# A change to a kernel

A Trainium2 kernel in raw Bass. Each change is traced through the code before it is run; then its result is given, and at the end why.

## The inputs

From the reference program:

~~~python
D_MODEL = 2048
BATCH = 1
SEQ = 256
DEPTH = 1
DEC_BATCH = 8
DEC_SEQ = 1
PAST_LEN = 1024
PAGE_SIZE = 128
N_HEADS = 8
HEAD_DIM = 64
V_DIM = 2 * HEAD_DIM
ATTN_QK = N_HEADS * 2 * HEAD_DIM
ATTN_WIDTH = N_HEADS * V_DIM
D_CONV = 1024
CONV_WIDTH = 3
D_FF = 5632
ROPE_THETA = 500000.0
ROT_DIM = HEAD_DIM // 4
Q_BLOCK = 128
LN_EPS = 1e-5
NEG_INF = -1e30
DEEPNORM_ALPHA = (2.0 * DEPTH) ** 0.25
DEEPNORM_BETA = (8.0 * DEPTH) ** -0.25
SPLIT_SIZES = (ATTN_QK, ATTN_QK, ATTN_WIDTH, D_CONV, D_CONV, D_CONV, D_MODEL, D_MODEL)
SPLIT_OFFSETS = [int(o) for o in np.cumsum(SPLIT_SIZES)[:-1]]
D_IN = int(sum(SPLIT_SIZES))
kernel_name = 'hybrid_diffattn_shortconv_macaron_deepnorm_step'
_drawn_inputs = setup_inputs
def setup_inputs(seed: int = 0) -> dict:
    key = jax.random.key(seed)
    ks = jax.random.split(key, 24)
    n_pages = PAST_LEN // PAGE_SIZE
    n_used = DEC_BATCH * n_pages
    n_pool = n_used + (n_used + 3) // 4
    def nrm(k, shape, scale):
        return jax.random.normal(k, shape, jnp.float32) * scale
    return {
        'x_prompt': nrm(ks[0], (BATCH, SEQ, D_MODEL), 1.0),
        'x_sample': nrm(ks[1], (DEC_BATCH, DEC_SEQ, D_MODEL), 1.0),
        'cache_k': nrm(ks[2], (DEPTH, n_pool, PAGE_SIZE, N_HEADS, V_DIM), 1.0),
        'cache_v': nrm(ks[3], (DEPTH, n_pool, PAGE_SIZE, N_HEADS, V_DIM), 1.0),
        'state_conv': nrm(ks[4], (DEPTH, DEC_BATCH, CONV_WIDTH - 1, D_CONV), 1.0),
        'page_table': jax.random.permutation(ks[5], n_pool)[:n_used].reshape(DEC_BATCH, n_pages).astype(jnp.int32),
        'ln_g': 1.0 + nrm(ks[6], (DEPTH, 3, D_MODEL), 0.02),
        'ln_b': nrm(ks[7], (DEPTH, 3, D_MODEL), 0.02),
        'ffn1_w_gate': nrm(ks[8], (DEPTH, D_MODEL, D_FF), D_MODEL ** -0.5),
        'ffn1_w_up': nrm(ks[9], (DEPTH, D_MODEL, D_FF), D_MODEL ** -0.5),
        'ffn1_w_down': nrm(ks[10], (DEPTH, D_FF, D_MODEL), D_FF ** -0.5 * DEEPNORM_BETA),
        'w_in': nrm(ks[11], (DEPTH, D_MODEL, D_IN), D_MODEL ** -0.5),
        'conv_w': nrm(ks[12], (DEPTH, CONV_WIDTH, D_CONV), CONV_WIDTH ** -0.5),
        'lambda_q1': nrm(ks[13], (DEPTH, HEAD_DIM), 0.1),
        'lambda_k1': nrm(ks[14], (DEPTH, HEAD_DIM), 0.1),
        'lambda_q2': nrm(ks[15], (DEPTH, HEAD_DIM), 0.1),
        'lambda_k2': nrm(ks[16], (DEPTH, HEAD_DIM), 0.1),
        'subln_g': 1.0 + nrm(ks[17], (DEPTH, V_DIM), 0.02),
        'w_attn_out': nrm(ks[18], (DEPTH, ATTN_WIDTH, D_MODEL), ATTN_WIDTH ** -0.5 * DEEPNORM_BETA),
        'w_conv_out': nrm(ks[19], (DEPTH, D_CONV, D_MODEL), D_CONV ** -0.5 * DEEPNORM_BETA),
        'w_o': nrm(ks[20], (DEPTH, D_MODEL, D_MODEL), D_MODEL ** -0.5 * DEEPNORM_BETA),
        'ffn2_w_gate': nrm(ks[21], (DEPTH, D_MODEL, D_FF), D_MODEL ** -0.5),
        'ffn2_w_up': nrm(ks[22], (DEPTH, D_MODEL, D_FF), D_MODEL ** -0.5),
        'ffn2_w_down': nrm(ks[23], (DEPTH, D_FF, D_MODEL), D_FF ** -0.5 * DEEPNORM_BETA),
    }
def setup_inputs(seed=0):
    import zlib
    import numpy as np
    out = dict(_drawn_inputs(seed))
    spreads = {}
    factors = {'lambda_q1': 7.841, 'lambda_k1': 8.0, 'lambda_q2': 7.725, 'lambda_k2': 8.0, 'subln_g': 8.0}
    for name, (base, spread) in spreads.items():
        noise = np.random.default_rng([zlib.crc32(name.encode()), seed]).standard_normal(out[name].shape)
        drawn = base * np.exp(spread * noise) if base else spread * noise
        out[name] = __import__('jax').numpy.asarray(drawn.astype(out[name].dtype))
    for name, factor in factors.items():
        out[name] = (out[name] * factor).astype(out[name].dtype)
    return out
~~~

## The kernel

This version passes the check below. Parts that the changes do not touch are left out, as marked.

~~~python
import itertools
from contextlib import ExitStack, contextmanager
import numpy as np
import concourse.bass as bass
from concourse import mybir
ALU = mybir.AluOpType
ACT = mybir.ActivationFunctionType
F32 = mybir.dt.float32
F32R = mybir.dt.float32r
I32 = mybir.dt.int32
AX = mybir.AxisListType.X
P = 128
D = 2048
T = 256
B = 8
N = T + B
F = 5632
HEADS, HD, VD = 8, 64, 128
DC = 1024
PAGE, PAGES = 128, 8
DT, FT, AT = D // P, F // P, DC // P
KC, MC = 2, 4
RING = 4
LEAD = 3
WARM = 8
WC = MC * P
ALPHA = 2.0 ** 0.25
# ... lines 28 to 40 stand in the diff
NEG = -1e30
ROT = 8
SLOTS = PAGES + 1
PT = 2
PAGE_SLOTS = 9
SEQS = 4
GROUPS = B // SEQS
HEAD_STATS = 22
LATE = DT - MC
# ... lines 50 to 56 left out
    def add(self, by=1):
# ... lines 58 to 84 left out
def program(nc, a, out):
    with ExitStack() as ctx:
# ... lines 87 to 98 left out
        TILE = N * 4
# ... lines 100 to 117 left out
        y_norm = shifted("y_norm", [P, DT, N], F32, x_at + DT * TILE)
# ... lines 119 to 122 left out
        ident = at("ident", [P, P])
        ones = at("ones", [P, P])
# ... lines 125 to 135 left out
        shift = at("shift", [P, N])
        mean_at = top
        mean = at("mean", [P, N])
        mean_sq = at("mean_sq", [P, N])
        rstd = at("rstd", [P, N])
# ... lines 141 to 151 left out
        EVEN, ODD, EARLY = RAW + 6, LATE // 2 * (RAW + 6) + 40, 3328
        NEXT, LOW, PAIR = RAW + 62, 640, 1296
# ... lines 154 to 158 left out
        def raw_tile(t, lo, cols):
            if t < LATE:
                first = 2 * PAIR + EARLY * lo + ODD * (t % 2) + EVEN * (t // 2)
            else:
                pair, k = divmod(t - LATE, KC)
                first = PAIR * pair + LOW * lo + NEXT * k
            return raw[:, first:first + cols]
        def early_columns(lo):
            first = 2 * PAIR + EARLY * lo
# ... lines 168 to 239 left out
        ps = ctx.enter_context(nc.psum_tensor("ps", [P, 8, 512], F32))
# ... lines 241 to 262 left out
        dve_step = sem("dve_step")
# ... lines 264 to 272 left out
        ln_mean = sem("ln_mean")
        ln_mean_sq = sem("ln_mean_sq")
        ln_inverse = sem("ln_inverse")
        ln_spread = sem("ln_spread")
        ln_centred = sem("ln_centred")
        pe_centred = sem("pe_centred")
        ln_spread_copied = sem("ln_spread_copied")
# ... lines 280 to 283 left out
        y_from_act = sem("y_from_act")
        y_from_dve = sem("y_from_dve")
        y_from_pool = sem("y_from_pool")
        ln_mean_copied = sem("ln_mean_copied")
# ... lines 288 to 355 left out
        y_stored = sem("y_stored")
# ... lines 357 to 381 left out
        SOFTMAX = [K_MULT[PAGES_K // 2 - 1] + 2, K_MULT[-1] + 2]
# ... lines 383 to 407 left out
        def _(sp):
            n = Count()
            def chunk(w, k0, col):
                sp.wait_ge(w_lo_ready, n.add())
                s = (n.n - 1) % RING
                src = w[k0 * P:(k0 + KC) * P, bass.ds(col, WC)].rearrange("(k p) n -> p k n", p=P)
                sp.dma_start(w_raw[:, s], src).then_inc(w_landed[s], 16)
            def x_pair(i):
                two = slice(KC * i, KC * (i + 1))
                sp.dma_start(y_norm[:, two], a["x_t"][:, two]).then_inc(x_in[i], 16)
# ... lines 418 to 445 left out
            def page_numbers(order, first, count):
                return nc.values_load_multi_w_load_instructions(
                    page_ids[0:1, order, first:first + count], engines=[mybir.EngineType.SP],
                    min_val=0, max_val=a["cache_k"].shape[1] - 1)[1]
            def page(cache, number, i):
                slot = i % PAGE_SLOTS
                sp.dma_start(kv_ring[:, slot], cache[0, bass.ds(number, 1)].rearrange("a k h e -> (a k) (h e)")
                             ).then_inc(kv_landed[slot], 16)
            numbers = {}
            def pages(x):
                for i, (_, kind, n_) in enumerate(PAGE_ORDER):
                    if PAGE_LOAD[i] != x:
                        continue
                    if i == 0:
                        sp.wait_ge(page_ids_in, 32)
                        sp.wait_ge(ln_mean, 1)
# ... lines 462 to 464 left out
                    if i >= PAGE_SLOTS:
                        _, was, m = PAGE_ORDER[i - PAGE_SLOTS]
                        if was == "k":
                            sp.wait_ge(k_free, m + 1)
                        else:
                            sp.wait_ge(v_free, m // SEQS + 1)
# ... lines 471 to 474 left out
                    chunk(a["w_in"][0], KC * c, p * WC)
                    pages((p - 2) * K_CH + c)
            x = 0
            for _, _, w, col, chunks in PANELS:
                for c in range(chunks):
                    chunk(a[w][0], KC * c, col)
                    pages(x)
                    x += 1
# ... lines 483 to 499 stand in the diff
        def _(pool):
            nc.gpsimd.memset(ones[:], 1.0).then_inc(made, 1)
            nc.gpsimd.memset(ident[:], 0.0).then_inc(made, 1)
            nc.gpsimd.memset(eps[:, 0:1], LN_EPS / ALPHA ** 2).then_inc(made, 1)
            nc.gpsimd.memset(eps[:, 1:2], LN_EPS).then_inc(made, 1)
            nc.gpsimd.memset(pick[:], 0.0).then_inc(made, 1)
            pool.wait_ge(made, 5)
            nc.gpsimd.affine_select(out=ident[:], in_=ident[:], compare_op=ALU.not_equal, fill=1.0, base=0,
                                    pattern=[[-1, P]], channel_multiplier=1).then_inc(made, 1)
            for g in range(GROUPS):
                for part in range(2):
                    if part == 1:
                        pool.wait_ge(made, 7 + 2 * g)
                    nc.gpsimd.affine_select(out=pick[:, g], in_=pick[:, g], compare_op=ALU.not_equal, fill=1.0,
                                            base=-(2 * g + part) * HEADS, pattern=[[-1, HEADS], [-P // SEQS, SEQS]],
# ... lines 515 to 523 left out
            def query(b):
                pool.dma_start(q_bcast[:, b % SEQS], q_scratch[b:b + 1].broadcast_to([P, DC])
                               ).then_inc(qb_landed[b % SEQS], 16)
            def gather_rotated(z):
                for half, c in itertools.product(range(2), range(2)):
                    first = c * HD + half * ROT
                    pool.dma_start(rot[c * HD:(c + 1) * HD, half], z[first:first + ROT, :, 0:T]).then_inc(rot_in, 16)
            def put_back(k, z):
                pool.wait_ge(roped, k)
                for half, c in itertools.product(range(2), range(2)):
                    first = c * HD + half * ROT
                    pool.dma_start(z[first:first + ROT, :, 0:T], rot[c * HD:(c + 1) * HD, half]).then_inc(rot_back, 16)
# ... lines 536 to 554 left out
            pool.wait_ge(ln_mean_copied, 1)
            for i in POOL_CENTRES:
                two = y[:, KC * i:KC * (i + 1)]
                nc.gpsimd.tensor_tensor(two, two, mean[:].rearrange("p (a n) -> p a n", a=1).broadcast_to([P, KC, N]),
                                        ALU.add).then_inc(ln_centred, 1)
            for t in POOL_SHIFTS:
                pool.wait_ge(ln_scaled, (NORMS - 1) * DT + KC * (t // KC + 1))
                nc.gpsimd.tensor_scalar(y_norm[:, t], y_norm[:, t], ln_g[:, NORMS - 1, t:t + 1], ln_b[:, NORMS - 1, t:t + 1],
                                        ALU.mult, ALU.add).then_inc(y_from_pool, 1)
        @block.tensor
        def _(pe):
# ... lines 566 to 579 left out
            def panel_chunk(banks, hi, lo, c, chunks, ready=None, first_bank=None, last_bank=None, by_tile=True):
                pe.wait_ge(w_lo_ready, n.add() + RING)
                s = (n.n - 1) % RING
                if c == 0 and ready is not None:
                    for k in range(KC):
                        pe.wait_ge(*ready(k))
                        for m in range(MC):
                            if k == 0:
                                bank_free(banks, m, first_bank, last_bank)
                            mm = products(banks, s, m, k, hi, lo, k, False)
                    mm.then_inc(w_used, 1)
# ... lines 591 to 593 left out
                if c < chunks - 1 or not by_tile:
                    for k, m in itertools.product(range(KC), range(MC)):
# ... lines 596 to 598 left out
                        mm = products(banks, s, m, k, hi, lo, c * KC + k, last)
                        if last and m < MC - 1:
                            mm.then_inc(tile_done, 1)
                    mm.then_inc(w_used, 1)
                    return
                for m in range(MC):
                    for k in range(KC):
                        kt = c * KC + k
                        mm = products(banks, s, m, k, hi, lo, kt, kt == chunks * KC - 1)
                    mm.then_inc(w_used if m == MC - 1 else tile_done, 1)
# ... lines 609 to 615 left out
            def side_by_side(hi, lo, chunks, ready):
# ... lines 617 to 629 left out
                for k in range(KC):
                    for s in range(1 - k, 2):
# ... lines 632 to 636 left out
                        for m in range(MC):
                            if k == 0:
                                bank_free(s, m, None, None)
                            mm = products(s, s, m, k, hi, lo, k, False)
                        if k == KC - 1:
                            mm.then_inc(w_used, 1)
# ... lines 643 to 645 left out
            def panel_by_tile(banks, hi, lo, chunks):
# ... lines 647 to 652 left out
                for m in range(MC):
                    for c, s in zip((chunks - 2, chunks - 1), slots):
                        for k in range(KC):
                            kt = c * KC + k
                            mm = products(banks, s, m, k, hi, lo, kt, kt == chunks * KC - 1)
                        if m == MC - 1:
                            mm.then_inc(w_used, 1)
                        elif c == chunks - 1:
                            mm.then_inc(tile_done, 1)
# ... lines 662 to 670 left out
            def first_panels(k):
                for banks, c in itertools.product(range(2), range(K_CH)):
# ... lines 673 to 677 left out
                    for m in range(MC):
# ... lines 679 to 681 left out
                        for kk in range(KC):
# ... lines 683 to 687 left out
                            mm = nc.tensor.matmul(acc, wl, hi, start=False, stop=(kt == DT - 1))
                        if m == MC - 1:
                            mm.then_inc(w_used, 1)
                        elif c == K_CH - 1:
                            mm.then_inc(tile_done, 1)
# ... lines 693 to 710 left out
            def all_features(bank, x, start, stop):
                return nc.tensor.matmul(ps[:, bank, 0:N], ones[:], x, start=start, stop=stop)
            def by_block(bank, x, start, stop):
                for j in range(BLOCKS):
                    mm = nc.tensor.matmul(ps[QUARTER * j:QUARTER * (j + 1), bank, 0:BLOCK], ones[:, 0:QUARTER],
                                          x[:, BLOCK * j:BLOCK * (j + 1)], start=start, stop=stop, skip_group_check=True)
                return mm
            def out_and_norm(k, hi, lo, chunks, ready=None):
# ... lines 719 to 732 left out
                by_block(2, y_norm[:, DT - 2], True, False)
                all_features(0, one_sum[:], True, False)
                pe.wait_ge(out_of[1], uses[1](MC))
                by_block(1, y[:, DT - 1], False, True).then_inc(ln_sums, 1)
                pe.wait_ge(ln_partial, 2 * k)
                by_block(2, sq_sum[:], False, False)
                pe.wait_ge(ln_squared, 7 * k)
                by_block(2, y_norm[:, DT - 1], False, True).then_inc(ln_sums, 1)
                all_features(0, y[:, DT - 1], False, True).then_inc(ln_mean, 1)
                def keep(i, a):
                    nc.tensor.matmul(ps[:, CENTRE_BANKS[i % 2][a], 0:N], ident[:], y[:, KC * PE_CENTRES[i] + a],
                                     start=True, stop=False)
                def less_mean(i):
# ... lines 746 to 762 stand in the diff
                    for a in range(KC):
                        keep(i, a)
                    less_mean(i)
            def to_tokens(z, j, bank):
                for t in range(AT):
                    mm = nc.tensor.transpose(ps[:, bank + t // 4, (t % 4) * P:(t % 4 + 1) * P],
                                             z[:, t, j * P:(j + 1) * P], ident[:])
                mm.then_inc(turned, 1)
            def to_rows():
                nc.tensor.transpose(ps[0:ROWS, 4, 0:P], s_cols[:], ident[:]).then_inc(turned, 1)
            pe.sem_inc(w_used, RING)
            for banks in range(2):
                pe.sem_inc(out_of[banks], MC)
            pe.wait_ge(made, 1)
            for _ in range(WARM):
                nc.tensor.matmul(ps[:, 2 * MC - 1, 0:P], ones[:], ones[:], start=True, stop=True)
            ffn(1, 0, 1)
            first_panels(1)
            def prompt_scores(h):
# ... lines 782 to 786 left out
                if h > NORMED[0][-1]:
                    pe.wait_ge(o_turned, sum(h > heads[-1] for heads in NORMED))
                    pe.wait_ge(o_new_ready, sum(x + new < HEAD[h] for x, new in zip(SOFTMAX, NEW_TOKEN)))
                for c in range(2):
                    q, k = z_q[c * HD:(c + 1) * HD, h], z_k[c * HD:(c + 1) * HD, h]
                    nc.tensor.matmul(ps[:, 4 + c, 0:P], q[:, 0:P], k[:, 0:P], start=True, stop=True)
                    mm = nc.tensor.matmul(ps[:, 4 + c, P:3 * P], q[:, P:T], k[:, 0:T], start=True, stop=True)
                mm.then_inc(sc_done, 1)
            def turn_attention(h):
                pe.wait_ge(at_ready, h + 1)
                for b in range(3):
                    mm = nc.tensor.transpose(ps[:, 4, b * P:(b + 1) * P], attn[:, b], ident[:])
                mm.then_inc(at_turned, 1)
# ... lines 800 to 805 left out
            def turn_out(i):
                pe.wait_ge(o_normed, i + 1)
                for k in range(len(NORMED[i]) * PT):
                    mm = nc.tensor.transpose(ps[:, 4 + k // 4, (k % 4) * P:(k % 4 + 1) * P],
                                             o_tok[:, k // PT, k % PT], ident[:])
                mm.then_inc(o_kept, 1)
            def page_values(step):
# ... lines 813 to 818 left out
                for half in (1, 0) if step == 0 else (0, 1):
                    if step == 0 and half == 0:
                        pe.wait_ge(o_new_ready, 1)
                    for k in range(SEQS):
                        at_page = PAD * (1 - g) + (k * SLOTS + j) * 2 * HEADS
                        rows = slice(k * P // SEQS, (k + 1) * P // SEQS)
                        mm = nc.tensor.matmul(ps[rows, 6 + half], s_flat[:, at_page:at_page + P // SEQS],
                                              kv_ring[:, slots[k], half * WC:(half + 1) * WC],
                                              start=(j == 0), stop=(j == PAGES - 1), skip_group_check=True)
                mm.then_inc(v_free, 1)
            def middle(x):
# ... lines 830 to 834 left out
                if x == LAMBDA_SUM:
                    pe.wait_ge(lam_prod_ready, 2)
                    nc.tensor.matmul(ps[:, 7, 0:2], ones[0:HD, :], lam_prod[:], start=True, stop=True).then_inc(lam_sum, 1)
# ... lines 838 to 855 left out
                for g in range(GROUPS):
                    turn, sums = SOFTMAX_BANKS[g]
                    if x == SOFTMAX[g] - 1:
# ... lines 859 to 861 left out
                        nc.tensor.transpose(ps[0:64, turn, 0:P], s_max[:], ident[:]).then_inc(ss_turned, 1)
                    if x == SOFTMAX[g] + 1:
                        pe.wait_ge(ss_diag, g + 1)
                        nc.tensor.matmul(ps[:, turn, 0:64], ones[0:64], s_diag[:], start=True, stop=True).then_inc(ss_bcast, 1)
                    if x == SOFTMAX[g] + 7:
                        pe.wait_ge(ss_sums, g + 1)
                        nc.tensor.matmul(ps[:, sums, 0:64], ones[:], s_max[:], start=True, stop=True).then_inc(ss_den, 1)
# ... lines 869 to 881 left out
                if x == BY_HEAD:
                    pe.wait_ge(sums_ready, 1)
                    for h in range(HEADS):
                        at_col = (h % MC) * (P - 1)
                        mm = nc.tensor.transpose(ps[:, 6 + h // MC, at_col:at_col + P], s_sums[:, h * VD:(h + 1) * VD], ident[:])
                    mm.then_inc(by_head, 1)
                if x == BY_HEAD + 3:
                    pe.wait_ge(os_square, 1)
                    nc.tensor.matmul(ps[:, 7, 0:B * HEADS], ones[:], o_sqs[:], start=True, stop=True).then_inc(os_sumsq, 1)
# ... lines 891 to 903 left out
        def _(sc):
# ... lines 905 to 908 left out
            def split_hi(times):
                for _ in range(times):
# ... lines 911 to 914 left out
                    nc.scalar.activation(w_hi[:, s], w_raw[:, s], ACT.Copy).then_inc(w_hi_ready, 1)
# ... lines 916 to 938 left out
            def hi_pair(k, i):
                if k == 0:
                    two = slice(KC * i, KC * (i + 1))
                    sc.wait_ge(x_in[i], 16)
                    nc.scalar.activation(x_hi[:, two], y_norm[:, two], ACT.Copy).then_inc(x_hi_ready, 1)
                    return
                for t in range(KC * i, KC * (i + 1)):
                    sc.wait_ge(ln_scaled, (k - 1) * DT + t + 1)
# ... lines 947 to 971 left out
            def h_high(i, done):
                sc.wait_ge(*done)
                nc.scalar.activation(h_hi[:, bass.ds(i * MC, MC)], hid[:], ACT.Copy).then_inc(h_hi_ready, 1)
# ... lines 975 to 996 left out
            def square(tiles):
                nc.scalar.activation(y_norm[:, tiles], y[:, tiles], ACT.Square).then_inc(ln_squared, 1)
            def out_and_norm(k, chunks):
# ... lines 1000 to 1003 left out
                if k < NORMS:
                    nc.scalar.activation(early_columns(0), early_gb(k), ACT.Copy).then_inc(raw_hi_ready, 1)
# ... lines 1006 to 1020 left out
                for m in range(MC):
                    sc.wait_ge(out_of[1], out_n[1](m + 1 - MC))
                    square(slice(DT - MC + m, DT - MC + m + 1))
                if k < NORMS:
                    split_hi(1)
                    nc.scalar.activation(late_columns(0), late_gb(k), ACT.Copy).then_inc(raw_hi_ready, 1)
                    raw_tiles(k, range(LATE, DT))
                    split_hi(1)
                    sc.wait_ge(ln_mean, k)
                    nc.scalar.activation(mean_sq[:], mean[:], ACT.Square).then_inc(ln_mean_sq, 1)
                    split_hi(1)
                    sc.wait_ge(ln_var, k)
                    nc.scalar.activation(rstd[:], sq_sum[:], ACT.Sqrt, bias=eps[:, 0:1]).then_inc(ln_std, 1)
# ... lines 1034 to 1042 left out
                                first_panel_out(0, ACT.Silu, first_gu[:, 0])
                            split_hi(1)
                    split_hi(1)
                    return
                sc.wait_ge(ln_sums, 2 * k - 1)
                by_row = slice(0, BLOCKS * QUARTER)
                nc.scalar.activation(mean_sq[by_row, 0:BLOCK], ps[by_row, 1, 0:BLOCK], ACT.Square, scale=1.0 / D).then_inc(ln_mean_sq, 1)
                sc.wait_ge(ln_var, k)
# ... lines 1051 to 1067 stand in the diff
                nc.scalar.activation(dst, ps[:, bank:bank + 2].rearrange("p b n -> p (b n)"), ACT.Copy).then_inc(tok_ready, 1)
            def sample_rows(dst):
                k = tokens.n = tokens.n + 1
                sc.wait_ge(turned, k)
                nc.scalar.activation(dst, ps[0:ROWS, 4, 0:P], ACT.Copy).then_inc(tok_ready, 1)
            tokens.n = 0
            for k in range(KC):
                sc.dma_start(y_norm[:, k], a["x_t"][:, k]).then_inc(x_in_first if k == 0 else x_in[0], 16)
# ... lines 1076 to 1082 left out
            def prompt_exp(h):
                sc.wait_ge(sc_max, h + 1)
                for part in range(2):
                    for c in range(2):
                        blocks = prob[:, c, 0:1] if part == 0 else prob[:, c, 1:3]
                        i = 2 * part + c
                        nc.scalar.activation(blocks, blocks, ACT.Exp, bias=stats[:, h, 4 + i:5 + i],
                                             accum_out=stats[:, h, 8 + i:9 + i]).then_inc(sc_exp, 1)
            def attention_turned(h):
                sc.wait_ge(at_turned, h + 1)
                nc.scalar.activation(attn_t[:], ps[:, 4, 0:3 * P].rearrange("p (b q) -> p b q", b=3),
                                     ACT.Copy).then_inc(att_ready, 1)
            def prompt_out(h):
# ... lines 1096 to 1099 left out
                for part in range(2):
                    o = ps[:, 5, part * VD:(part + 1) * VD]
                    first = stats[:, h, 12 + 2 * part:13 + 2 * part]
                    nc.scalar.activation(o_tok[:, h - NORMED[i][0], part], o, ACT.Copy, scale=first)
                    nc.scalar.activation(o, o, ACT.Square, scale=first,
                                         accum_out=stats[:, h, 18 + part:19 + part]).then_inc(o_ready, 1)
# ... lines 1106 to 1124 left out
            def sample_columns(z):
                nc.scalar.activation(s_cols[:].rearrange("p (b t) -> p t b", t=AT), z[:, :, T:N], ACT.Copy).then_inc(cols_ready, 1)
# ... lines 1127 to 1129 left out
            for x in range(LEAD, MIDDLE + LEAD):
# ... lines 1131 to 1151 left out
                if x == K_TURN + LEAD + 6:
                    sc.wait_ge(s_roped, 2)
                    sc.dma_start(out["k_sample"].rearrange("b (t d) -> (b t) d", d=P), qk_s[:]).then_inc(k_sample_stored, 16)
                if x == LATE_STORES:
                    sc.wait_ge(rot_back, 2 * ROT_BACK)
                    sc.dma_start(out["k_prompt_t"].rearrange("(t p) n -> p t n", p=P), z_k[:, :, 0:T]).then_inc(k_prompt_stored, 16)
                if x == LATE_STORES + 3:
                    sc.wait_ge(tok_ready, 4)
                    sc.dma_start(out["v_prompt"].rearrange("(j p) e -> p j e", p=P), v_tok[:]).then_inc(kv_stored, 16)
                if x == V_TURN + LEAD + 1:
                    tokens(v_tok[:, 0], 4)
                    tokens(v_tok[:, 1], 6)
                    nc.scalar.activation(v_new[:], z_v[:, :, T:N], ACT.Copy).then_inc(v_new_ready, 1)
                if x == V_TURN + LEAD + 2:
                    sc.wait_ge(v_new_ready, 1)
                    sc.dma_start(out["v_sample_t"], v_new[:]).then_inc(kv_stored, 16)
# ... lines 1168 to 1173 left out
                for i, heads in enumerate(NORMED):
# ... lines 1175 to 1178 left out
                    if x == NORM[i] + LEAD + 2:
                        sc.wait_ge(o_kept, i + 1)
                        nc.scalar.activation(
                            o_all[:, heads[0]:heads[-1] + 1, 0:T],
                            ps[:, 4:6].rearrange("p b n -> p (b n)")[:, 0:len(heads) * T].rearrange("p (h n) -> p h n", n=T),
                            ACT.Copy, scale=subln[:]).then_inc(o_turned, 1)
# ... lines 1185 to 1189 left out
                if x == SOFTMAX[1] + 12:
                    sc.wait_ge(ss_attn, 2)
                    sc.wait_ge(v_free, PAGES)
                    nc.scalar.activation(s_rows, s_attn(1), ACT.Copy).then_inc(ss_kept, 1)
                if x == CONV + 4:
                    sc.wait_ge(conv_new_ready, 4)
                    nc.scalar.activation(conv_last[:], u[:, :, T - 2:T], ACT.Copy).then_inc(conv_last_ready, 1)
# ... lines 1197 to 1200 left out
                for half in range(2):
                    if x == CONV + 20 + half:
                        sc.wait_ge(conv_done, half + 1)
                        four = slice(MC * half, MC * (half + 1))
                        nc.scalar.activation(yc_hi[:, four], conv_o[:, four], ACT.Copy).then_inc(conv_hi, 1)
# ... lines 1206 to 1212 left out
                if x == BY_HEAD + 5:
                    sc.wait_ge(seqs_out, 1)
                    nc.scalar.activation(o_sqs[:].rearrange("p (h b) -> p h b", b=B), o_all[:, :, T:N], ACT.Square).then_inc(os_square, 1)
# ... lines 1216 to 1220 left out
                if t >= 0:
# ... lines 1222 to 1227 left out
                    nc.scalar.activation(o_hi[:, t:t + KC], o_all[:, t:t + KC], ACT.Copy).then_inc(o_hi_ready, 1)
# ... lines 1229 to 1240 left out
        def _(v):
# ... lines 1242 to 1246 left out
            def then(ins):
                ins.then_inc(dve_step, 1)
                v.wait_ge(dve_step, own.add())
# ... lines 1250 to 1264 left out
            def residual(t0, shifted=False):
                part = y[:, bass.ds(t0, MC)]
# ... lines 1267 to 1278 left out
            def over_tiles(x, tiles):
                return x.rearrange("p (a n) -> p a n", a=1).broadcast_to([P, tiles, N])
# ... lines 1281 to 1286 left out
            def centre(i):
                two = y[:, KC * i:KC * (i + 1)]
# ... lines 1289 to 1307 left out
            def lo_pair(k, i):
                if k == 0:
                    two = slice(KC * i, KC * (i + 1))
# ... lines 1311 to 1314 left out
                for t in range(KC * i, KC * (i + 1)):
                    v.wait_ge(ln_out, (k - 1) * DT + t + 1)
# ... lines 1317 to 1339 left out
            def norm_and_apply(k, chunks, factor):
# ... lines 1341 to 1345 left out
                sum_four(sq_sum, y_norm, 3 * MC).then_inc(ln_partial, 1)
                split_lo(2)
                v.wait_ge(ln_sums, 2 * k)
                V.tensor_scalar(mean[:], ps[:, MC, 0:N], 1.0 / D, None, ALU.mult).then_inc(ln_mean, 1)
# ... lines 1350 to 1356 left out
                v.wait_ge(ln_mean, k)
# ... lines 1358 to 1375 left out
            def first_panel_out(banks, dst):
# ... lines 1377 to 1382 left out
                V.tensor_tensor(dst, acc[:, :, 0:N], over_tiles(rstd[:], MC), ALU.mult).then_inc(out_of[banks], MC)
# ... lines 1384 to 1388 left out
            def out_and_norm(k, chunks, factor):
# ... lines 1390 to 1395 left out
                sum_four(one_sum, y, 0, first=True).then_inc(ln_first, 1)
# ... lines 1397 to 1399 left out
                V.tensor_tensor(y[:, 0:MC], y[:, 0:MC], over_tiles(shift[:], MC), ALU.subtract).then_inc(ln_shifted, 1)
# ... lines 1401 to 1412 left out
                for p in range(1, 3):
# ... lines 1414 to 1422 left out
                    then(sum_four(sq_sum, y_norm, MC * p))
# ... lines 1424 to 1431 left out
                def add_squares(m, signal=None):
                    v.wait_ge(ln_squared, 7 * k - 3 + m)
                    ins = V.tensor_tensor(sq_sum[:], sq_sum[:], y_norm[:, DT - MC + m], ALU.add)
                    if signal is None:
                        then(ins)
                    else:
                        ins.then_inc(signal, 1)
                def add_sums(m):
# ... lines 1440 to 1443 left out
                    ins = V.tensor_tensor(one_sum[:], one_sum[:], y[:, DT - MC + m], ALU.add)
                    if m < MC - 2:
                        then(ins)
                    else:
                        ins.then_inc(ln_partial, 1)
                    if m == 1:
                        add_squares(0)
                residual_panel(1, chunks, 3 * MC, factor, after=add_sums)
                v.wait_ge(ln_sums, 2 * k)
                v.wait_ge(ln_mean_sq, k)
                by_row = slice(0, BLOCKS * QUARTER)
                V.scalar_tensor_tensor(sq_sum[by_row, 0:BLOCK], ps[by_row, 2, 0:BLOCK], 1.0 / D, mean_sq[by_row, 0:BLOCK],
# ... lines 1456 to 1465 stand in the diff
                        v.wait_ge(ln_centred, POOL_CENTRES.index(i) + 1)
                    elif i in PE_CENTRES:
                        j = PE_CENTRES.index(i)
                        v.wait_ge(pe_centred, j + 1)
                        first, second = CENTRE_BANKS[j % 2]
                        v.wait_ge(ln_spread_copied, 1)
                        centred = ps[:, first:second + 1:second - first, 0:N]
                        inverse = shift[:].rearrange("p (j n) -> p j n", n=BLOCK)
                    V.tensor_tensor(y_norm[:, two].rearrange("p a (j n) -> p a j n", n=BLOCK),
                                    centred.rearrange("p a (j n) -> p a j n", n=BLOCK),
                                    inverse.rearrange("p (a j) n -> p a j n", a=1).broadcast_to([P, KC, BLOCKS, BLOCK]),
                                    ALU.mult).then_inc(ln_scaled, KC)
                v.wait_ge(ln_scaled, k * DT)
                for t in DVE_SHIFTS:
                    V.tensor_scalar(y_norm[:, t], y_norm[:, t], ln_g[:, k - 1, t:t + 1], ln_b[:, k - 1, t:t + 1],
                                    ALU.mult, ALU.add).then_inc(y_from_dve, 1)
# ... lines 1482 to 1554 left out
            def rope_prompt():
                for f in range(2):
                    ins = V.tensor_tensor(rot_t[:, f], rot[:], rot_cs[:, f].rearrange("p (a n) -> p a n", a=1)
# ... lines 1558 to 1582 left out
            def prompt_attn(h):
# ... lines 1584 to 1590 left out
                for i, b in ((0, slice(0, 1)), (1, slice(1, 3))):
                    ins = V.scalar_tensor_tensor(attn[:, b].rearrange("p b k -> p (b k)"),
# ... lines 1593 to 1596 left out
            def head_norm(i):
                heads = slice(NORMED[i][0], NORMED[i][-1] + 1)
                v.wait_ge(o_std, i + 1)
                rstd = stats[:, heads, 20:22]
# ... lines 1601 to 1621 left out
            def softmax(x, g):
                first = SOFTMAX[g]
# ... lines 1624 to 1660 left out
            def conv(x):
                taps = [conv_state[:, :, :, 0], conv_state[:, :, :, 1], u[:, :, T:N]]
                for half in range(2):
# ... lines 1664 to 1673 left out
                    for back in (1, 2):
                        if x == CONV + 5 + 4 * back + 2 * half:
                            for t in range(MC * half, MC * (half + 1)):
                                ins = V.scalar_tensor_tensor(conv_o[:, t, back:T], u[:, t, 0:T - back], conv_w[:, 2 - back, t:t + 1],
# ... lines 1678 to 1686 left out
                if x == CONV + 2:
                    V.tensor_copy(conv_new[:, :, :, 0], conv_state[:, :, :, 1]).then_inc(conv_new_ready, 1)
                    V.tensor_copy(conv_new[:, :, :, 1], u[:, :, T:N]).then_inc(conv_new_ready, 1)
                    for j in range(3):
                        ins = V.tensor_tensor(conv_t[:, j], taps[j],
# ... lines 1692 to 1707 left out
            for x in range(LEAD, MIDDLE + LEAD):
# ... lines 1709 to 1762 left out
                if x == BY_HEAD + LEAD + 1:
                    v.wait_ge(by_head, 1)
                    v.wait_ge(o_new_ready, 2)
                    for four in range(2):
                        heads = slice(MC * four, MC * (four + 1))
                        sums = ps[:, 6 + four].rearrange("p (h k g x s) -> p x s h g k", h=MC, k=SEQS, g=GROUPS, x=2)[:, 0, MC * four]
                        o = o_all[:, heads, T:N].rearrange("p h (g k) -> p h g k", k=SEQS)
                        ins = V.tensor_tensor(o, sums, o_new[:, heads].rearrange("p h (g k) -> p h g k", k=SEQS), ALU.add)
                    ins.then_inc(seqs_out, 1)
                if x == BY_HEAD + 8:
                    v.wait_ge(os_std, 1)
                    then(V.reciprocal(o_sqs[:], o_sqs[:]))
                    V.scalar_tensor_tensor(o_all[:, :, T:N], o_all[:, :, T:N], subln[:],
                                           o_sqs[:].rearrange("p (h b) -> p h b", b=B), ALU.mult, ALU.mult).then_inc(o_scaled, 1)
# ... lines 1777 to 1795 left out
                    V.tensor_tensor(m_lo[:, four], sig_conv[:, four], m_hi[:, four].bitcast(F32), ALU.subtract).then_inc(m_ready, 1)
            out_and_norm(2, K_CH, 1.0 / ALPHA)
            ffn(2, norm=3)
def rope_tables():
    inv = np.power(np.float32(500000.0), -np.arange(0, 2 * ROT, 2, dtype=np.float32) / np.float32(2 * ROT))
    ang = (np.arange(PAGE * PAGES + 1, dtype=np.float32)[:, None] * inv.astype(np.float32)).astype(np.float32)
    both = np.stack([np.cos(ang), np.sin(ang)]).astype(np.float32)
    prompt = np.broadcast_to(both[:, :T].transpose(2, 0, 1)[None, :, None], (2, ROT, HEADS, 2, T)).reshape(P, 2, T)
# ... lines 1804 to 1810 stand in the diff
    from concourse.bass_utils import run_bass_kernel_spmd
    x = {k: np.asarray(v) for k, v in inputs.items()}
    feats = lambda v, t: v.reshape(-1, t, P).transpose(2, 0, 1)
    arrays = {k: x[k] for k in _PLAIN}
    arrays |= {
        "x_t": np.concatenate([x["x_prompt"][0], x["x_sample"][:, 0]]).T.reshape(DT, P, N).transpose(1, 0, 2),
        "page_table": x["page_table"].reshape(1, -1),
        "page_table_by_step": x["page_table"].reshape(B // SEQS, SEQS, PAGES).transpose(0, 2, 1).reshape(1, -1),
        "ln_g": feats(x["ln_g"], DT), "ln_b": feats(x["ln_b"], DT), "conv_w": feats(x["conv_w"], AT),
        "state_conv": x["state_conv"][0].reshape(B, 2, AT, P).transpose(3, 2, 0, 1),
        "rope_prompt": rope_tables()[0], "rope_sample": rope_tables()[1],
        "subln_g": x["subln_g"].reshape(P, 1),
        "lambdas": np.concatenate([x["lambda_" + k] for k in ("q1", "k1", "q2", "k2")]).T,
    }
    nc = bacc.Bacc("TRN2", target_bir_lowering=False, num_devices=1)
    feed, args, outs = {}, {}, {}
    for name, v in arrays.items():
        v = np.ascontiguousarray(v)
        feed["in_" + name] = v
        args[name] = nc.dram_tensor("in_" + name, v.shape, mybir.dt.from_np(v.dtype), kind="ExternalInput").ap()
    for name, shape in _OUTS.items():
        outs[name] = nc.dram_tensor("out_" + name, shape, F32, kind="ExternalOutput").ap()
# ... lines 1833 to 1839 stand in the diff
            r["conv_prompt_t"].transpose(2, 1, 0).reshape(1, 1, 2, DC),
            r["k_sample"].reshape(1, B, 1, *heads), r["v_sample_t"].transpose(2, 1, 0).reshape(1, B, 1, *heads),
            r["conv_sample_t"].transpose(2, 3, 1, 0).reshape(1, B, 2, DC))
~~~

## The check

Each version is built for the chip and then run in the instruction-level simulator with its race detector on. The run must end, and the outputs must be finite and agree with the reference within bounds. A version can fail by a data race, a semaphore race, a deadlock, NaN or inf, wrong values, a read of memory that it has not written, or a refusal by the build. The simulator fills memory that was never written with NaN and refuses most reads of bytes that still belong to an earlier tile. The race detector takes semaphore waits and drains, with what follows from them, as order. Queue order serves between TensorE's matmuls and transposes, except in the row-tile case below; on another engine it does not order a compute instruction's write after an earlier compute instruction's read, whatever the distance. It also counts as data races, when nothing orders them, two engines on one PSUM bank and 32-partition quadrant, reads included; two matmuls from different row tiles of one tiling mode into one bank and quadrant; and two Pool instructions in which different Q7 cores both read or both write the same 16 partitions, the cores being counted from each operand's start partition. A wait on an engine's compute instruction covers its earlier compute instructions. Most reads of SBUF or PSUM bytes last written under another tensor's name are refused, padding included.

## Change 1, to the kernel above

~~~diff
--- before.py
+++ after.py
@@ -28,13 +28,14 @@
 LN_EPS = 1e-5
 NORMS = 3
 PAIRS = DT // KC
-POOL_CENTRES = (1, 3, 5, 7)
-PE_CENTRES = (2, 4, 6)
-CENTRE_BANKS = (0, 4), (6, 7)
+POOL_CENTRES = (1, 3, 5)
+PE_CENTRES = (2, 4, 7)
+DVE_CENTRES = (0, 6)
+CENTRE_BANKS = (4, 5), (6, 7)
 BLOCKS, BLOCK, QUARTER = 3, 88, 32
-ACT_SHIFTS = (0, 1, 2, 3, 4, 5, 6, 7, 10, 11, 12)
-POOL_SHIFTS = (8, 9, 13)
-DVE_SHIFTS = (14, 15)
+ACT_SHIFTS = (0, 1, 2, 3, 4, 5, 6, 8, 10, 12)
+POOL_SHIFTS = (7, 9, 11, 13, 14)
+DVE_SHIFTS = (15,)
 ROWS = B * AT
 LAMBDA_INIT = 0.8 - 0.6
 SCALE = HD ** -0.5
@@ -483,17 +484,15 @@
             out_proj(a["w_attn_out"][0], A_CH)
             out_proj(a["w_o"][0], K_CH)
             ffn(a["ffn2_w_gate"][0], a["ffn2_w_up"][0], a["ffn2_w_down"][0])
-            y_out = out["y_t"].rearrange("(t p) n -> p t n", p=P)
-            for i in range(PAIRS - 2):
-                two = slice(KC * i, KC * (i + 1))
-                if KC * i in POOL_SHIFTS:
-                    sp.wait_ge(y_from_pool, POOL_SHIFTS.index(KC * i) + KC)
-                else:
-                    sp.wait_ge(y_from_act, ACT_SHIFTS.index(KC * i) + KC)
-                sp.dma_start(y_out[:, two], y_norm[:, two]).then_inc(y_stored, 16)
-            sp.wait_ge(y_from_dve, len(DVE_SHIFTS))
-            sp.dma_start(y_out[:, DT - KC:DT], y_norm[:, DT - KC:DT]).then_inc(y_stored, 16)
-            sp.wait_ge(y_stored, 16 * PAIRS)
+            y_out = out["y_t"]
+            stores = [slice(0, 1), slice(1, KC)] + [slice(KC * i, KC * (i + 1)) for i in range(1, PAIRS - 1)]
+            for part in stores:
+                sp.wait_ge(y_from_act, sum(t < part.stop for t in ACT_SHIFTS))
+                from_pool = sum(t < part.stop for t in POOL_SHIFTS)
+                if from_pool > 0:
+                    sp.wait_ge(y_from_pool, from_pool)
+                sp.dma_start(y_out[:, part], y_norm[:, part]).then_inc(y_stored, 16)
+            sp.wait_ge(y_stored, 16 * (len(stores) + 1))
             sp.wait_ge(kv_stored, 16 * 2)
             sp.wait_ge(conv_stored, 16 * 2)
         @block.gpsimd
@@ -746,17 +745,15 @@
                     for a in range(KC):
                         mm = nc.tensor.matmul(ps[:, CENTRE_BANKS[i % 2][a], 0:N], ident[:], mean[:], start=False, stop=True)
                     mm.then_inc(pe_centred, 1)
-                keep(0, 1)
+                for a in range(KC):
+                    keep(0, a)
                 pe.wait_ge(ln_inverse, 1)
-                for first in (1, 1 + MC):
-                    for j in range(BLOCKS):
-                        row = slice(QUARTER * j, QUARTER * j + 1)
-                        mm = nc.tensor.matmul(ps[:, first + j, 0:BLOCK], ones[row], rstd[row, 0:BLOCK], start=True, stop=True)
-                    mm.then_inc(ln_spread, 1)
+                for j in range(BLOCKS):
+                    row = slice(QUARTER * j, QUARTER * j + 1)
+                    mm = nc.tensor.matmul(ps[:, 1 + j, 0:BLOCK], ones[row], rstd[row, 0:BLOCK], start=True, stop=True)
+                mm.then_inc(ln_spread, 1)
                 pe.wait_ge(ln_mean_copied, 1)
-                keep(0, 0)
                 less_mean(0)
-                pe.wait_ge(ln_spread_copied, 1)
                 for i in range(1, len(PE_CENTRES)):
                     if i >= 2:
                         pe.wait_ge(ln_scaled, (NORMS - 1) * DT + KC * (PE_CENTRES[i - 2] + 1))
@@ -1051,17 +1048,17 @@
                 nc.scalar.activation(rstd[by_row, 0:BLOCK], sq_sum[by_row, 0:BLOCK], ACT.Sqrt, bias=eps[by_row, 0:1]).then_inc(ln_std, 1)
                 sc.wait_ge(ln_mean, k)
                 nc.scalar.activation(mean[:], ps[:, 0, 0:N], ACT.Copy, scale=-1.0 / D).then_inc(ln_mean_copied, 1)
-                sc.wait_ge(ln_spread, 2)
-                nc.scalar.activation(shift[:].rearrange("p (j n) -> p j n", n=BLOCK), ps[:, 1 + MC:2 * MC, 0:BLOCK], ACT.Copy
+                sc.wait_ge(ln_spread, 1)
+                nc.scalar.activation(shift[:].rearrange("p (j n) -> p j n", n=BLOCK), ps[:, 1:1 + BLOCKS, 0:BLOCK], ACT.Copy
                                      ).then_inc(ln_spread_copied, 1)
                 for t in ACT_SHIFTS:
                     sc.wait_ge(ln_scaled, (k - 1) * DT + KC * (t // KC + 1))
                     nc.scalar.activation(y_norm[:, t], y_norm[:, t], ACT.Identity, bias=ln_b[:, k - 1, t:t + 1],
                                          scale=ln_g[:, k - 1, t:t + 1]).then_inc(y_from_act, 1)
-                two = slice(DT - 2 * KC, DT - KC)
-                sc.wait_ge(y_from_act, len(ACT_SHIFTS))
+                two = slice(DT - KC, DT)
                 sc.wait_ge(y_from_pool, len(POOL_SHIFTS))
-                sc.dma_start(out["y_t"].rearrange("(t p) n -> p t n", p=P)[:, two], y_norm[:, two]).then_inc(y_stored, 16)
+                sc.wait_ge(y_from_dve, len(DVE_SHIFTS))
+                sc.dma_start(out["y_t"][:, two], y_norm[:, two]).then_inc(y_stored, 16)
             def tokens(dst, bank):
                 k = tokens.n = tokens.n + 1
                 sc.wait_ge(turned, k)
@@ -1456,10 +1453,15 @@
                                        ALU.mult, ALU.subtract).then_inc(ln_var, 1)
                 v.wait_ge(ln_std, k)
                 V.reciprocal(rstd[by_row, 0:BLOCK], rstd[by_row, 0:BLOCK]).then_inc(ln_inverse, 1)
-                v.wait_ge(ln_mean_copied, 1)
-                then(V.tensor_tensor(y[:, 0:KC], y[:, 0:KC], over_tiles(mean[:], KC), ALU.add))
+                v.wait_ge(ln_mean, k)
+                def less_mean(i):
+                    two = y[:, KC * i:KC * (i + 1)]
+                    then(V.scalar_tensor_tensor(two, over_tiles(ps[:, 0, 0:N], KC), -1.0 / D, two, ALU.mult, ALU.add))
+                less_mean(DVE_CENTRES[0])
                 v.wait_ge(ln_spread, 1)
                 for i in range(PAIRS):
+                    if i == DVE_CENTRES[1] - 1:
+                        less_mean(i + 1)
                     two = slice(KC * i, KC * (i + 1))
                     centred, inverse = y[:, two], ps[:, 1:1 + BLOCKS, 0:BLOCK]
                     if i in POOL_CENTRES:
@@ -1804,7 +1806,7 @@
     return prompt, np.broadcast_to(both[:, -1], (ROWS, 2, ROT))
 _PLAIN = ["cache_k", "cache_v", "ffn1_w_gate", "ffn1_w_up", "ffn1_w_down", "w_in", "w_attn_out", "w_conv_out",
           "w_o", "ffn2_w_gate", "ffn2_w_up", "ffn2_w_down"]
-_OUTS = {"y_t": (D, N), "k_prompt_t": (DC, T), "v_prompt": (T, DC), "k_sample": (B, DC), "v_sample_t": (P, AT, B),
+_OUTS = {"y_t": (P, DT, N), "k_prompt_t": (DC, T), "v_prompt": (T, DC), "k_sample": (B, DC), "v_sample_t": (P, AT, B),
          "conv_prompt_t": (P, AT, 2), "conv_sample_t": (P, AT, B, 2)}
 def kernel(**inputs):
     import concourse.bacc as bacc
@@ -1833,7 +1835,7 @@
     program(nc, args, outs)
     r = run_bass_kernel_spmd(nc, [feed], core_ids=[0]).results[0]
     r = {k: r["out_" + k] for k in _OUTS}
-    yt = r["y_t"].T
+    yt = r["y_t"].transpose(2, 1, 0).reshape(N, D)
     heads = (HEADS, VD)
     return (yt[:T].reshape(1, T, D), yt[T:].reshape(B, 1, D),
             r["k_prompt_t"].T.reshape(1, 1, T, *heads), r["v_prompt"].reshape(1, 1, T, *heads),
~~~

### Trace

1. The hunks, in order.
- Constants: `POOL_CENTRES` (1,3,5), `PE_CENTRES` (2,4,7), new `DVE_CENTRES` (0,6), `CENTRE_BANKS` (4,5),(6,7); the shift tiles are dealt anew over ACT, Pool and DVE.
- SP stores: `y_t` indexed directly, a `stores` list, waits on `y_from_act` and `y_from_pool`, new final count of `y_stored`.
- PE last norm: both `keep(0, a)` moved ahead of `ln_inverse`; one rstd spread into banks 1-3 instead of two (1-3 and 5-7); `ln_spread` rises by 1 only; `pe.wait_ge(ln_spread_copied, 1)` removed.
- ACT: waits `ln_spread >= 1`, copies `shift` from banks 1-3; its store is tiles 14-15, waiting on `y_from_pool` and `y_from_dve`.
- DVE: waits `ln_mean` instead of `ln_mean_copied`; new `less_mean` reads `ps[:, 0, 0:N]` directly for pairs 0 and 6.
- Host: `y_t` has shape (P, DT, N) and is transposed back.

2. Coverage of pairs and tiles. DT = 16, KC = 2, PAIRS = 8. Pool centres 1,3,5; PE 2,4,7; DVE 0,6: all eight once. Shifts: ACT 0-6,8,10,12; Pool 7,9,11,13,14; DVE 15: sixteen tiles, each once.

3. SP store counts. `stores` = [0:1], [1:2], then i = 1..6: [2:4] ... [12:14], eight entries. First: `part.stop` = 1, ACT count 1, Pool 0. Middle, [6:8]: ACT tiles below 8 number 7, Pool 1 (tile 7). Last, stop 14: ACT 10, Pool 4 (7,9,11,13). Both lists ascend, so the count covers the needed tiles. The final wait is 16·9 = 144: eight SP stores and one ACT store. Tile 14 is Pool's fifth and tile 15 DVE's only, which match `y_from_pool >= 5` and `y_from_dve >= 1`. The dropped `y_from_act` wait guarded tile 12, no longer in ACT's store.

4. Host layout. `transpose(2, 1, 0)` gives (N, DT, P); the reshape puts feature t·128 + p in column order, the inverse of `x_t`'s layout. Values agree.

5. Bank 0, the writers and readers. PE writes it: `all_features(0, y[:, DT - 1], False, True).then_inc(ln_mean, 1)`. Increments of `ln_mean`: `norm_and_apply` gives one each for k = 1, 2, and PE's gives the third, so k = 3 is met by PE's matmul.
ACT reads it:
`sc.wait_ge(ln_mean, k)`
`nc.scalar.activation(mean[:], ps[:, 0, 0:N], ACT.Copy, scale=-1.0 / D).then_inc(ln_mean_copied, 1)`.
DVE now reads it:
`v.wait_ge(ln_mean, k)` then `less_mean(0)`, whose first input is `over_tiles(ps[:, 0, 0:N], KC)`.
Both reads span 128 partitions, all four quadrants of bank 0.

6. Is anything between those two reads? ACT's order: Sqrt with `then_inc(ln_std, 1)`, then the wait on `ln_mean`, then the bank 0 copy. DVE's order: `v.wait_ge(ln_std, k)`, reciprocal, `v.wait_ge(ln_mean, k)`, `less_mean(0)`. The `ln_std` wait covers ACT up to the Sqrt, which stands before the copy, so the copy is not covered. In the other direction ACT's waits before the copy are `ln_var` (DVE's variance op, earlier than `less_mean`) and `ln_mean` (PE). The wait that kept DVE behind the copy, `v.wait_ge(ln_mean_copied, 1)`, is deleted in this hunk, and the old DVE op read `mean` in SBUF rather than PSUM. The lines from the variance op to `less_mean(0)` are printed in full. The Trainium skill, PSUM — Partial Sum Buffer, states that two different engines on one bank and quadrant collide even when both only read, and the check counts this as a data race. Both reads are released by nearly the same event: ACT's copy directly follows its Sqrt and DVE's follows by one reciprocal. An unordered ScalarE read and VectorE read of bank 0.

7. Banks 1-3 after the single spread. PE writes them with `mm.then_inc(ln_spread, 1)`. ACT: `sc.wait_ge(ln_spread, 1)`, then the copy from `ps[:, 1:1 + BLOCKS, 0:BLOCK]` into `shift`. DVE: `v.wait_ge(ln_spread, 1)`, then trip i = 0 with `inverse = ps[:, 1:1 + BLOCKS, 0:BLOCK]`. At i = 0 neither branch is taken; i = 1 waits only on `ln_centred`, from Pool, which waited on `ln_mean_copied`, the ACT instruction before the `shift` copy. `v.wait_ge(ln_spread_copied, 1)` first appears at i = 2. ACT's first wait on DVE after the copy is `ln_scaled`, too late to order it. The old code gave ACT its own banks 5-7 for this reason. A second pair of unordered reads, on trips 0 and 1.

8. The second DVE `less_mean`, at i = 5 for pair 6. By then DVE has waited on `pe_centred`, which follows `pe.wait_ge(ln_mean_copied, 1)`, and on `ln_spread_copied`; ACT's bank 0 read is done. No PE write to bank 0 follows, since `CENTRE_BANKS` no longer holds it. `then(...)` orders the write of `y` before the read at i = 6. Ordered.

9. The removed `pe.wait_ge(ln_spread_copied, 1)`. It kept `keep(1, a)` off banks 6-7 while ACT read 5-7. ACT now reads 1-3, so that reason is gone. For i = 2, `keep` rewrites banks 4-5 after `ln_scaled >= 32 + 2·(2+1) = 38`, reached when DVE has scaled pair 2 out of those banks. DVE at i = 7 takes j = 2, waits `pe_centred >= 3`, banks `CENTRE_BANKS[0]` = 4:6:1. PE needs only pair 2 from DVE, so no cycle forms.

10. `keep(0, 0)` into bank 4 and `keep(0, 1)` into bank 5, ahead of `ln_inverse`. Bank 4 was written at this point before; bank 5 is new here. The last panel's evacuation of those banks is behind `pe.wait_ge(out_of[1], uses[1](MC))` for DVE and `ln_squared` for ACT's SBUF squares. The lines of `residual_panel` are left out.

11. Operand legality of the new DVE op. One tensor input from PSUM, one from SBUF, an immediate scalar, output in SBUF, shape [128, 2, 264] fp32. The Trainium skill, PSUM — Partial Sum Buffer, allows one PSUM tensor input per VectorE instruction. The arithmetic is sum·(−1/D) + y, the centred value.

12. Semaphore totals. `ln_spread` now gets one increment and both waiters ask for 1. `ln_scaled` waits for ACT tile 12 and Pool tile 14 are 32 + 14 = 46 and 32 + 16 = 48, both reachable by DVE's single ordered stream.

13. Weighing. Counts, layout and operands hold, and no deadlock appears. Two bank conflicts remain with no wait or drain between the parties on any schedule: ACT's mean copy against DVE's `less_mean(0)` on bank 0, met first, and ACT's `shift` copy against DVE's trips 0 and 1 on banks 1-3. The run is expected to stop with a data race on PSUM bank 0.

Verdict before the run: it fails with a data race (chance of passing: 2 in 100).

### Result

The version failed with a data race.

~~~text
PsumBankConflict: PSUM bank conflict (core 0): DVE READ(ps) and the earlier Activation READ(ps) both use PSUM bank 0, partitions 0-31, and nothing orders them: the earlier instruction is Activation instruction #1164 and engine DVE is only synchronized with Activation instructions through #1163.
Prior Instruction I-18693 : ACT Activation wait:S[ln_mean]>=3 out=[dt.float32@mean_71_set:[[264, 128], [1, 264]]] in=[dt.float32@ps_set:[[4096, 128], [1, 264]], 0, -0.00048828125, 0] func=ActivationFunctionType.Copy  update:S[ln_mean_copied]++1
Current Instruction I-21279 : DVE TensorScalarPtr wait:S[ln_mean]>=3 out=[dt.float32@y_54_set+4:[[4228, 128], [1, 528]]] in=[dt.float32@ps_set:[[4096, 128], [0, 2], [1, 264]], -0.00048828125, dt.float32@y_54_set+4:[[4228, 128], [1, 528]]] op0=AluOpType.mult reverse0=False op1=AluOpType.add reverse1=False apply_transpose=False is_tensor_scalar_addr=False is_scalar_tensor_tensor=True is_tensor_tensor_scan=False negate_second_output=False  update:S[dve_step]++1
~~~

## Trying a fix

Steps 5 and 6 found this: DVE I-21279 is `less_mean(0)`, ACT I-18693 the `mean` copy, instruction #1164, and DVE is synchronized only through #1163. DVE must wait on `ln_mean_copied`. Step 7's unordered pair on banks 1-3 likewise needs `ln_spread_copied` before trip 0.

~~~diff
--- before.py
+++ after.py
@@ -1454,10 +1454,10 @@
                 v.wait_ge(ln_std, k)
                 V.reciprocal(rstd[by_row, 0:BLOCK], rstd[by_row, 0:BLOCK]).then_inc(ln_inverse, 1)
-                v.wait_ge(ln_mean, k)
+                v.wait_ge(ln_mean_copied, 1)
                 def less_mean(i):
                     two = y[:, KC * i:KC * (i + 1)]
                     then(V.scalar_tensor_tensor(two, over_tiles(ps[:, 0, 0:N], KC), -1.0 / D, two, ALU.mult, ALU.add))
                 less_mean(DVE_CENTRES[0])
-                v.wait_ge(ln_spread, 1)
+                v.wait_ge(ln_spread_copied, 1)
                 for i in range(PAIRS):
                     if i == DVE_CENTRES[1] - 1:
~~~

Each ACT copy now completes before DVE reads the same banks, and each ACT copy itself waits on the PE write, so that order carries over. ACT needs only `ln_inverse` through PE, which DVE signals before both waits, so no cycle forms. No count changes. The remaining risk is a hidden fault: bank 5 is now written before `ln_inverse`, and the evacuation lines of `residual_panel` are left out. Chance of passing: 90 in 100.

The patched version passed the check.

The pass confirms the patch: both ACT reads finish before DVE reads those banks, which cures the fault. The patched version was not run on a chip. No run tested the wait for banks 1-3 alone. The wait on `ln_mean_copied` is the one that the change had deleted; the single spread and the direct reads of bank 0 stay. "ACT needs only `ln_inverse` through PE" is false: ACT also waits on DVE's `ln_var`, and PE on `ln_partial`, all raised earlier, so no cycle forms.

## Why change 1 failed

The rule, from the message and from the Trainium skill, PSUM — Partial Sum Buffer: two engines on one bank and quadrant must be ordered, even when both only read. That page reports error 1004 and wrong read data on trn2 when such reads overlap, so a chip is exposed too. Before the change DVE took the mean from SBUF behind ACT's copy, and ACT filled `shift` from its own banks, 5-7.

The trace in hindsight. Step 6 decided it: it showed that `ln_std` covers ACT only up to the Sqrt and that the deleted wait was the sole order between the two bank 0 reads. One phrase of step 1 is false: only `keep(0, 0)` moved ahead of the `ln_inverse` wait, since `keep(0, 1)` already stood there; this did not bear on the verdict. Step 5's count of the `ln_mean` increments and step 10's clearing of bank 5 rested on left-out lines; the message confirms the threshold 3, and the pass reports no conflict on bank 5. Step 7's conflict on banks 1-3 was never reported by a run: the first stopped at bank 0, and the patched version already orders it.

To carry over. When a change moves an engine's read from an SBUF copy to the PSUM source and swaps its wait from the copier's semaphore to the producer's, check whether the copying engine still reads that bank; a semaphore that releases two readers does not by itself order them with each other.
